# A change to a kernel

A Trainium2 kernel in Tile. Each change is traced through the code before it is run; then its result is given, and at the end why.

## The inputs

From the reference program:

~~~python
D_MODEL = 1024
BATCH = 1
SEQ = 2048
DEPTH = 1
HEAD_DIM = 64
N_ATTN_HEADS = 12
ATTN_WIDTH = N_ATTN_HEADS * HEAD_DIM
N_FOURIER_GROUPS = 4
FOURIER_GROUP_DIM = 64
FOURIER_WIDTH = N_FOURIER_GROUPS * FOURIER_GROUP_DIM
MIX_WIDTH = ATTN_WIDTH + FOURIER_WIDTH
IN_PROJ_WIDTH = 3 * ATTN_WIDTH + FOURIER_WIDTH
DILATED_PATTERNS = ((128, 1), (512, 4), (2048, 16))
N_REL_BUCKETS = 32
REL_MAX_DISTANCE = 1024
D_FF = 2816
CONV_WIDTH = 3
EPS = 1e-6
NEG_INF = -1e30
kernel_name = "hymba_dilated_fnet_convglu_block"
_first_inputs = setup_inputs
_narrow_inputs = setup_inputs
~~~

The reference program's inputs, by name, type and shape:

~~~text
x: float32 [1, 2048, 1024]
norm_mix_gain: float32 [1, 1024]
w_in: float32 [1, 1024, 2560]
attn_out_gain: float32 [1, 768]
rel_bias_table: float32 [32, 12]
fourier_w: float32 [1, 4, 64, 64]
fourier_b: float32 [1, 4, 64]
fourier_out_gain: float32 [1, 256]
w_out: float32 [1, 1024, 1024]
norm_ffn_gain: float32 [1, 1024]
w_gate: float32 [1, 1024, 2816]
w_val: float32 [1, 1024, 2816]
conv_w: float32 [1, 3, 2816]
conv_b: float32 [1, 2816]
w_down: float32 [1, 2816, 1024]
final_norm_gain: float32 [1024]
~~~

## The kernel

This version passes the check below. Parts that the changes do not touch are left out, as marked.

~~~python
import math
from contextlib import ExitStack
import numpy as np
import concourse.bass as bass
import concourse.tile as tile
import concourse.bass_isa as bass_isa
from concourse import mybir
F32 = mybir.dt.float32
F16 = mybir.dt.float16
BF16 = mybir.dt.bfloat16
I32 = mybir.dt.int32
AF = mybir.ActivationFunctionType
OP = mybir.AluOpType
AX = mybir.AxisListType.X
PSUM = bass.MemoryType.PSUM
DRAM = bass.MemoryType.DRAM
S = 2048
D = 1024
# ... lines 19 to 21 left out
KT = D // 128
AW = NH * HD
FW = 256
DFF = 2816
NF = DFF // 128
NK = NF // 2
EPS = 1e-6
# ... lines 29 to 33 left out
R_MIX, R_ATT, R_FOU, R_FFN, R_CW, R_CB = 0, 8, 14, 16, 24, 24 + 3 * NF
N_ROWS = R_CB + NF
def _shape_constants():
# ... lines 37 to 41 left out
    for b, (_, d) in enumerate(BRANCHES):
# ... lines 43 to 59 left out
    hi = tw.astype(np.float16)
    lo = (tw - hi.astype(np.float64)).astype(np.float16)
    dft = np.stack([hi, lo], 0).transpose(3, 2, 1, 0, 4).copy()
# ... lines 63 to 65 left out
    for k, m in enumerate((np.cos(a), np.sin(a))):
# ... lines 67 to 75 left out
def sub(ap, off, dims):
    return bass.AP(tensor=ap.tensor, offset=ap.offset + off, ap=dims)
class Block:
    def __init__(self, tc, io, dbg=None, pairs=NP, stop=None):
        self.tc, self.nc, self.io = tc, tc.nc, io
# ... lines 81 to 84 left out
    def all_max(self, amax, name, n=1):
        t = self.small.tile([128, n], F32, name=name + "_a")
        self.nc.gpsimd.partition_all_reduce(t, amax, 128, bass_isa.ReduceOp.absmax)
        return t
    def pow2(self, amax, up, name, n=1, reduced=False):
        nc, sm = self.nc, self.small
# ... lines 91 to 96 left out
        inv = sm.tile([128, n], F32, name=name + "_i")
        nc.vector.tensor_scalar(inv, p, 2.0 ** -up, None, op0=OP.mult)
        return s, inv
    def split(self, hi, lo, src, scale):
        nc = self.nc
        nc.scalar.activation(hi, src, AF.Copy, scale=scale)
        nc.vector.scalar_tensor_tensor(lo, src, scale, hi, op0=OP.mult, op1=OP.subtract)
    def split_w(self, hi, lo, src, scale):
        nc = self.nc
        nc.vector.tensor_scalar(src, src, scale, None, op0=OP.mult)
        nc.scalar.activation(hi, src, AF.Copy)
        nc.gpsimd.tensor_tensor(lo, src, hi, op=OP.subtract)
# ... lines 109 to 116 stand in the diff
            nc.vector.tensor_scalar(v, v, EPS, None, op0=OP.add)
        y = sm.tile([128, n], F32, name=name + "_y")
        nc.scalar.activation(y, v, AF.Sqrt)
        r = sm.tile([128, n], F32, name=name + "_r")
        nc.vector.reciprocal(r, y)
        t = sm.tile([128, n], F32, name=name + "_t")
        nc.vector.tensor_tensor(t, r, v, op=OP.mult)
        nc.vector.tensor_tensor(t, t, r, op=OP.mult)
        nc.vector.tensor_scalar(t, t, -0.5, 1.5, op0=OP.mult, op1=OP.add)
        nc.vector.tensor_tensor(r, r, t, op=OP.mult)
        return r
    def rsqrt(self, r, v, name):
        nc, sm = self.nc, self.small
        t = sm.tile([128, v.shape[-1]], F32, name=name + "_q")
        tt, ts = nc.vector.tensor_tensor, nc.vector.tensor_scalar
# ... lines 132 to 138 left out
    def mm3(self, out, lh, ll, rh, rl, first, last):
# ... lines 140 to 142 left out
        t.matmul(out, ll, rh, start=False, stop=last)
    def dma(self, dst, src):
        return self.nc.sync.dma_start(dst, src)
    def in_order(self, i0, i1=None):
        last = {}
        for i in self.nc.cur_bb.bb.instructions[i0:i1]:
            if i.engine in last:
                self.tc.add_manual_dep(i, last[i.engine].name, mybir.DependencyInfo(
                    mybir.DependencyClass.NoSync, mybir.DependencyReason.DATA), reason="order")
            last[i.engine] = i
    def run(self):
        tc, nc, io = self.tc, self.nc, self.io
        with ExitStack() as ctx:
            ec = ctx.enter_context
            self.const = ec(tc.tile_pool(name="const", bufs=1))
            self.dram = ec(tc.tile_pool(name="dram", bufs=1, space=DRAM))
            with self.pool("smK", 1) as self.small:
# ... lines 160 to 162 left out
            self.x2_d = self.dram.tile([S, D], F32, name="x2_d")
            self.wst = ec(self.pool("wst", 2))
            with ExitStack() as mid:
                ec = mid.enter_context
                with self.pool("smA", 3) as self.small:
# ... lines 168 to 172 left out
                self.gc = ctx.enter_context(self.pool("ga", 1))
                self.A0 = self.gc.tile([128, 7, 2, 4, 128], F16, name="A0")
                self.small = ec(self.pool("smB", 3))
                self.h2T = ec(self.pool("h2", 1)).tile([128, 2, KT, S], F16, name="h2T")
                self.out_proj()
                if self.stop == "x2":
# ... lines 179 to 181 left out
            with self.pool("smD", 3) as self.small:
                self.down()
    def pool(self, name, bufs, space=None, **kw):
        if space is None:
            return self.tc.tile_pool(name=name, bufs=bufs, reuse_waits="tile", **kw)
        return self.tc.tile_pool(name=name, bufs=bufs, space=space, reuse_waits="tile", **kw)
    def consts(self):
        nc, io, c = self.nc, self.io, self.const
# ... lines 190 to 194 left out
        for r0, n, key, off in ((R_MIX, 8, "norm_mix_gain", 0), (R_ATT, 6, "attn_out_gain", 0),
                                (R_FOU, 2, "fourier_out_gain", 0), (R_FFN, 8, "norm_ffn_gain", 0),
                                (R_CW, 3 * NF, "conv_w", 0), (R_CB, NF, "conv_b", 0)):
            nc.scalar.dma_start(rows[r0:r0 + n], sub(io[key], off, [[128, n], [1, 128]]))
        self.vec = c.tile([128, 128], F32, name="vec")
        with self.tc.tile_pool(name="psc", bufs=1, space=PSUM) as ps:
            t = ps.tile([128, 512], F32, name="t")
            nc.tensor.transpose(t[:, :128], rows, self.eye)
            nc.vector.tensor_copy(self.vec, t[:, :128])
        rp.release()
        vec = self.vec
        gm = c.tile([128, 4], F32, name="gm")
        for j, (a, b) in enumerate(((R_MIX, R_ATT), (R_ATT, R_FOU), (R_FOU, R_FFN), (R_FFN, R_CW))):
            nc.vector.tensor_reduce(gm[:, j:j + 1], vec[:, a:b], axis=AX, op=OP.max, apply_absolute_value=True)
# ... lines 209 to 211 left out
        sm = c.tile([128, 4], F32, name="sm")
# ... lines 213 to 218 left out
        for j, (a, b) in ((0, (R_MIX, R_ATT)), (1, (R_ATT, R_FFN)), (3, (R_FFN, R_CW))):
            nc.vector.tensor_scalar(self.gs[:, a:b], vec[:, a:b], sm[:, j:j + 1], None, op0=OP.mult)
    def load_w(self, src, col, width, row_w, kts, tag, up=13, split_pool=None, name=None):
        nc = self.nc
        st = self.wst.tile([128, kts, width], F32, name="wst_" + tag)
        nc.sync.dma_start(st, sub(src, col, [[row_w, 128], [128 * row_w, kts], [1, width]]))
        am = self.small.tile([128, 1], F32, name="am_" + tag)
        nc.vector.tensor_reduce(am, st.rearrange("p k n -> p (k n)"), axis=AX, op=OP.max, apply_absolute_value=True)
        s, inv = self.pow2(am, up, "w" + tag)
# ... lines 228 to 230 left out
    def to_T(self, rows_of, dst, kt0, kts, gcol, mk, n_t0, n_t):
        nc = self.nc
        for k in range(kts):
# ... lines 234 to 236 left out
            sl = slice(n_t0 * 128, (n_t0 + n_t) * 128)
            self.split(dst[:, 0, kt0 + k, sl], dst[:, 1, kt0 + k, sl], t[:, :n_t * 128],
                       self.gs[:, gcol + k:gcol + k + 1])
    def mixer(self):
        tc, nc, io = self.tc, self.nc, self.io
# ... lines 242 to 244 left out
        with ExitStack() as ctx:
# ... lines 246 to 249 left out
            with self.pool("fu", 1) as fu, self.pool("pv", 1) as pv, self.pool("psS", 1, PSUM) as self.ps:
# ... lines 251 to 272 left out
                with self.pool("fg", 1, side="right") as fg:
                    v1 = self.v_units(pv, 1)
# ... lines 275 to 291 left out
    def bias_vectors(self, bv):
        nc, io, c = self.nc, self.io, self.const
        if True:
# ... lines 295 to 301 left out
            for j in range(3):
                t = self.mmtile()
                sl = slice(j * 384, (j + 1) * 384)
# ... lines 305 to 314 left out
    def x_chunk(self, xr, c):
        nc, io = self.nc, self.io
        rows = []
        for j in range(4):
# ... lines 319 to 321 left out
            sq = xr.tile([128, D], BF16, name="sq", bufs=1)
            ss = self.small.tile([128, 1], F32, name="xss")
# ... lines 324 to 332 left out
    def values(self, pv, wv, j, t2s):
        nc, io, hT = self.nc, self.io, self.hT
        w, inv = wv
# ... lines 336 to 339 left out
        for t2 in t2s:
            o = self.mmtile()
            for a in range(2):
                tok = slice((2 * t2 + a) * 128, (2 * t2 + a + 1) * 128)
# ... lines 344 to 360 left out
    def qk_max(self, i):
        if i == 0:
            self.qk_m = self.small.tile([128, 2], F32, name="am_qk")
        self.nc.vector.tensor_reduce(self.qk_m[:, i:i + 1], self.qk_w[:, i].rearrange("p k n -> p (k n)"), axis=AX, op=OP.max,
                                     apply_absolute_value=True)
        if i:
            self.qk_m = self.all_max(self.qk_m, "wqk", 2)
    def qk_scale(self, p):
        nc, st = self.nc, self.qk_w
        s, inv = self.pow2(self.qk_m, 13, "wqk", 2, reduced=True)
# ... lines 371 to 393 left out
    def qk_units(self, p):
# ... lines 395 to 400 left out
        def part(c, i, k):
            sl = slice(c * 512, (c + 1) * 512)
# ... lines 403 to 408 left out
            hi = qp.tile([128, 512], F16, name="qkh", bufs=2)
            lo = qp.tile([128, 512], F16, name="qkl", bufs=2) if i == 0 else Kl[:, sl]
# ... lines 411 to 435 left out
        self.bias[p, b] = t
# ... lines 437 to 450 left out
    def plan(self, p):
        at = lambda n, fn: self.timers.setdefault(40 * p + n, []).append(fn)
        n = p + 1
        last = n == self.pairs
# ... lines 455 to 492 left out
    def attention(self, hT):
        nc, tc = self.nc, self.tc
        i0 = len(nc.cur_bb.bb.instructions)
        self.timers, self.pipe, self.R0, self.Ro, self.bias, self.vb = {}, [], {}, {}, {}, {}
# ... lines 497 to 504 left out
        for p in range(self.pairs):
# ... lines 506 to 508 left out
            for b in self.order(p):
                for R, groups, fin in self.batches(p, b):
                    for tiles, h, t0, done in groups:
# ... lines 512 to 519 left out
                        if p + 2 == self.pairs and count == 36:
                            assert next(fill, None) is None
                            hT.release()
                            self.wp = tc.alloc_tile_pool(name="wp", bufs=1, side="right", reuse_waits="tile")
# ... lines 524 to 604 left out
    def mixed(self, p, q4, Rs, e, eng, put):
        m = self.merge(p, Rs, e, eng)
        store = lambda: self.rows_dma(m.rearrange("p (t h) r -> p t h r", h=2), self.attn_d, p * 128, AW, 1, 0,
# ... lines 608 to 623 left out
        for pp, tt, dims, tok in parts:
# ... lines 625 to 631 left out
    def group(self, p, h, b, tiles, R, t0):
# ... lines 633 to 636 left out
        hs = slice(h * 64, h * 64 + 64)
# ... lines 638 to 655 left out
        (Tq, Kd, Kl), alpha, bias, vb = self.qk[p], self.al[p], self.bias[p, b], self.vb[p, b]
# ... lines 657 to 710 left out
        nc, sm = self.nc, self.small
# ... lines 712 to 721 left out
        nc, at, sm = self.nc, self.at, self.small
# ... lines 723 to 739 left out
    def fourier_in(self, wf, uT, c):
        sl = slice(c * 512, (c + 1) * 512)
# ... lines 742 to 748 left out
    def channel_map(self, xr):
        nc, io, sm = self.nc, self.io, self.small
# ... lines 751 to 766 left out
        cw = self.fu.tile([128, 2, 2, 2, 128], F16, name="cw")
        self.split(cw[:, 0], cw[:, 1], cwf, s[:, 0:1])
        self.cw, self.cinv = cw, self.const.tile([128, 1], F32, name="cinv")
        nc.vector.tensor_copy(self.cinv, cinv)
    def fourier(self, fp, uT, inv, fill):
        nc, io, sm = self.nc, self.io, self.small
        cw, cinv = self.cw, self.cinv
        self.kap = self.const.tile([128, 4], F32, name="kap")
        kp = self.kap[:, 0:1]
        nc.vector.tensor_tensor(kp, inv, cinv, op=OP.mult)
# ... lines 777 to 782 left out
        X = [G[:, r] for r in range(9)]
        Y = [None] + [G[:, 8 + r] for r in range(1, 8)]
        def residue(r, n):
# ... lines 786 to 789 left out
            tok = slice(r, S - 15 + r, 16)
# ... lines 791 to 799 left out
        A, B = OP.add, OP.subtract
        tt = nc.vector.tensor_tensor
# ... lines 802 to 816 left out
    def dft16(self, fp, X, Y):
        nc, io = self.nc, self.io
        tt = nc.vector.tensor_tensor
        stt = nc.vector.scalar_tensor_tensor
        ts = nc.vector.tensor_scalar
        A, B, M = OP.add, OP.subtract, OP.mult
# ... lines 823 to 831 left out
        tt(X[0], X[0], X[8], op=A)
# ... lines 833 to 843 left out
        def ends(s1, C, Sn):
            put(s1, C, Sn, B)
            put(16 - s1, C, Sn, A)
        tt(a, E[0], E[4], op=A)
        tt(b, E[0], E[4], op=B)
        tt(e, E[1], E[3], op=A)
        tt(f, E[1], E[3], op=B)
        tt(E[0], a, E[2], op=A)
        put(0, E[0], e, A)
        put(8, E[0], e, B)
        tt(a, a, E[2], op=B)
        tt(E[1], Mm[1], Mm[3], op=B)
        ends(4, a, E[1])
        stt(E[1], f, c, b, op0=M, op1=A)
        stt(E[3], f, -c, b, op0=M, op1=A)
        tt(e, Mm[1], Mm[3], op=A)
        stt(a, e, c, Mm[2], op0=M, op1=A)
        stt(b, e, c, Mm[2], op0=M, op1=B)
# ... lines 862 to 864 left out
        stt(g, O[2], c, O[0], op0=M, op1=A)
        stt(h, O[2], -c, O[0], op0=M, op1=A)
        ts(a, O[1], k1, None, op0=M)
        stt(a, O[3], k3, a, op0=M, op1=A)
# ... lines 869 to 871 left out
        tt(C1, g, a, op=A)
        tt(C7, g, a, op=B)
        tt(C3, h, b, op=A)
        tt(C5, h, b, op=B)
        g, h = X[8], X[7]
        stt(g, Pp[2], c, Y4, op0=M, op1=A)
        stt(h, Pp[2], c, Y4, op0=M, op1=B)
        ts(a, Pp[1], k3, None, op0=M)
        stt(a, Pp[3], k1, a, op0=M, op1=A)
        ts(b, Pp[1], k1, None, op0=M)
        stt(b, Pp[3], -k3, b, op0=M, op1=A)
        tt(e, a, g, op=A)
        ends(1, C1, e)
        tt(f, a, g, op=B)
        ends(7, C7, f)
        tt(Y[1], b, h, op=A)
        ends(3, C3, Y[1])
        tt(Y[2], b, h, op=B)
        ends(5, C5, Y[2])
    def out_weights(self, fp):
        nc, io, sm = self.nc, self.io, self.small
# ... lines 893 to 895 left out
        for n in range(2):
            st, am = [], sm.tile([128, 2], F32, name="am_o")
            for i in range(2):
                t = self.wst.tile([128, KT, 256], F32, name="wst_v")
                nc.sync.dma_start(t, sub(io["w_out"], n * 512 + i * 256, [[D, 128], [128 * D, KT], [1, 256]]))
                nc.vector.tensor_reduce(am[:, i:i + 1], t.rearrange("p k n -> p (k n)"), axis=AX, op=OP.max,
                                        apply_absolute_value=True)
                st.append(t)
            nc.vector.tensor_tensor(am[:, 0:1], am[:, 0:1], am[:, 1:2], op=OP.max)
            s, inv = self.pow2(am[:, 0:1], 13, "wo")
# ... lines 906 to 911 left out
    def fourier_out(self):
        nc, io, sm = self.nc, self.io, self.small
# ... lines 914 to 917 left out
        rows, stat = {}, {}
# ... lines 919 to 924 left out
        def squares(g, q):
            if q == 0:
                stat[g] = sm.tile([128, 8], F32, name="fss")
            for i in (2 * q, 2 * q + 1):
                sq = self.wp.tile([128, AW], F32, name="fo", bufs=2)
                nc.scalar.activation(sq[:, :FW], rows[8 * g + i], AF.Square, accum_out=stat[g][:, i:i + 1])
        def norm(g):
            ss = stat[g]
# ... lines 933 to 938 left out
        def scale(g, h):
            for i in range(4 * h, 4 * h + 4):
                t = rows[8 * g + i]
                nc.vector.tensor_scalar(t, t, stat[g][:, i:i + 1], None, op0=OP.mult)
        def turn(c, k):
# ... lines 944 to 948 left out
            sl = slice(c * 512, (c + 1) * 512)
# ... lines 950 to 1002 left out
    def square_rows(self, c):
        self.ss = self.small.tile([128, 4], F32, name="mss")
        for j in range(4):
            sq = self.wp.tile([128, AW], F32, name="fo", bufs=2)
            self.nc.scalar.activation(sq, self.rows[c][j], AF.Square, accum_out=self.ss[:, j:j + 1])
    def scale_rows(self, c):
        nc, sm, ss = self.nc, self.small, self.ss
# ... lines 1010 to 1019 left out
    def out_proj(self):
        tc, nc, io, sm = self.tc, self.nc, self.io, self.small
        with ExitStack() as ctx:
# ... lines 1023 to 1025 left out
            w, mTs, hs = self.wo, self.mTs, {}
            mk = lambda: ps.tile([128, 512], F32, name="tr", bufs=4)
            def project(c, j):
                mT = mTs[c]
                x = op.tile([128, D], F32, name="x2", bufs=2)
                p = op.tile([128, D], F32, name="p2", bufs=2)
                self.tok_dma(x, 4 * c + j, io["x"], D)
                self.tok_dma(p, 4 * c + j, self.p_d, D)
                js = slice(j * 128, (j + 1) * 128)
                for n in range(2):
                    ns = slice(n * 512, (n + 1) * 512)
# ... lines 1037 to 1041 left out
                self.tok_dma(x, 4 * c + j, self.x2_d, D, out=True)
                sq = op.tile([128, D], BF16, name="sq", bufs=1)
                ss = sm.tile([128, 1], F32, name="xss")
                nc.scalar.activation(sq, x, AF.Square, accum_out=ss)
                r = self.rstd(ss, D, "xr")
                h = op.tile([128, D], F32, name="h2", bufs=6)
                nc.vector.tensor_scalar(h, x, r, None, op0=OP.mult)
                hs.setdefault(c, []).append(h)
            def turned(c):
                for k in range(KT):
                    t = mk()
                    for j in range(4):
                        nc.tensor.transpose(t[:, j * 128:(j + 1) * 128], hs[c][j][:, k * 128:(k + 1) * 128], self.eye)
                    cuts = [(slice(0, 512), 512 * c - 64)]
                    if c == 0:
                        cuts = [(slice(0, 64), 0), (slice(64, 128), S - 64), (slice(128, 512), 64)]
                    for sl, t0 in cuts:
                        d = slice(t0, t0 + sl.stop - sl.start)
                        self.split(self.h2T[:, 0, k, d], self.h2T[:, 1, k, d], t[:, sl], self.gs[:, R_FFN + k:R_FFN + k + 1])
# ... lines 1061 to 1078 left out
    def glu(self):
        tc, nc, io = self.tc, self.nc, self.io
        H = S // 2
        self.a_d = self.dram.tile([NF, 128, S], F32, name="a_d")
        self.a_max = self.gc.tile([128, 3, NF], F32, name="a_max")
        nc.vector.memset(self.a_max[:, 2], 0.0)
        self.wmax = self.gc.tile([128, NF], F32, name="wmax")
        self.winv = self.gc.tile([128, NK], F32, name="winv")
        self.wscl = self.gc.tile([128, NK], F32, name="wscl")
        h = self.h2T
        with ExitStack() as ctx:
            ec = ctx.enter_context
            T = ec(self.pool("T", 1, side="right")).tile([128, 3, 2, 4, H], F16, name="T")
            gp = self.gp = ec(self.pool("gp", 1))
            ps = self.psC = ec(self.pool("psC", 1, PSUM))
            B = {"11": h[:, :, 0:4, :H], "12": h[:, :, 0:4, H:], "21": h[:, :, 4:8, :H], "22": h[:, :, 4:8, H:]}
            B.update(T1=T[:, 0], T2=T[:, 1], T3=T[:, 2], T4=B["12"])
            self.A1 = gp.tile([128, 7, 2, 4, 128], F16, name="A1")
            W = [self.W0, self.glu_weights(1, False)]
            def prod(n, a, b, first=True, last=True, again=False, halves=False):
                for cs in ((0,), (1,)) if halves else ((0, 1),):
                    for k in range(4):
                        for (x, y) in ((0, 0), (0, 1), (1, 0)):
                            for c in cs:
                                sl = slice(c * 512, (c + 1) * 512)
                                nc.tensor.matmul(bank[n][:, sl], A[:, a, x, k], B[b][:, y, k, sl],
                                                 start=first and k == 0 and (x, y) == (0, 0),
                                                 stop=last and k == 3 and x == 1, skip_group_check=again)
            A, inv = W[0]
            bank = {n: ps.tile([128, H], F32, name=n) for n in "XYZW"}
            for n, a, b in (("X", 0, 1), ("Z", 3, 2)):
                prod(n, a, "11", last=False)
                prod(n, b, "21", first=False)
            for n, a, b in (("Y", 0, 1), ("W", 3, 2)):
                prod(n, a, "12", last=False)
                prod(n, b, "22", first=False)
            go = ec(self.pool("go", 1))
            gt, val = [go.tile([128, S], F32, name=n) for n in ("gt", "val")]
            with self.pool("tt", 1) as tt:
                self.h_sums(tt, B)
            ga = ec(self.pool("gact", 1))
            for j in range(NF):
                if j:
                    gt, val = [go.tile([128, S], F32, name=n) for n in ("gt", "val")]
                else:
                    for n, d in (("X", gt[:, :H]), ("Y", gt[:, H:]), ("Z", val[:, :H]), ("W", val[:, H:])):
                        nc.scalar.activation(d, bank[n], AF.Copy)
                if j:
                    A, inv = W[j % 2]
                    bank = {n: ps.tile([128, H], F32, name=n) for n in "XYZW"}
                    p1 = ga.tile([128, H], F32, name="p1")
                    add, sub_ = OP.add, OP.subtract
                    tt_ = nc.vector.tensor_tensor
                    end = j == NF - 1
                    u1, u2 = gt[:, H:], val[:, H:]
                    prod("X", 0, "11")
                    nc.scalar.activation(p1, bank["X"], AF.Copy)
# ... lines 1136 to 1162 stand in the diff
                    self.down_first()
    def h_sums(self, tt, B):
        nc = self.nc
        H = S // 2
        v, g = nc.vector.tensor_tensor, nc.gpsimd.tensor_tensor
        A_, S_ = OP.add, OP.subtract
        b = [{n: [B[n][:, y, k] for y in range(2)] for n in B} for k in range(4)]
        def diff(x, y):
            t = tt.tile([128, H], F32, name="t", bufs=3)
            d = tt.tile([128, H], F32, name="d", bufs=2)
# ... lines 1173 to 1176 left out
        def out(dst, t, eng):
            nc.scalar.activation(dst[0], t, AF.Copy)
            eng(dst[1], t, dst[0], op=S_)
        for k in range(4):
            t1 = diff(b[k]["12"], b[k]["11"])
            t = tt.tile([128, H], F32, name="t", bufs=3)
# ... lines 1183 to 1190 left out
    def glu_weights(self, j, plain):
        nc, io, sm = self.nc, self.io, self.small
        f = self.wst.tile([128, KT, 256], F32, name="wst_v").rearrange("p (s k) n -> p s (k n)", s=4)
        for i, key, k0, n in ((0, "w_gate", 0, 8), (2, "w_val", 4, 4), (3, "w_val", 0, 4)):
            nc.sync.dma_start(f[:, i:i + n // 4].rearrange("p s (k n) -> p (s k) n", n=128),
                              sub(io[key], k0 * 128 * DFF + j * 128, [[DFF, 128], [128 * DFF, n], [1, 128]]))
        am = sm.tile([128, 2], F32, name="am_g")
        for i in range(2):
            nc.vector.tensor_reduce(am[:, i:i + 1], f[:, 2 * i:2 * i + 2].rearrange("p s n -> p (s n)"), axis=AX,
                                    op=OP.max, apply_absolute_value=True)
        s, inv = self.pow2(am, 12, "wg", 2)
        nc.vector.tensor_scalar(inv, inv, self.ginv[:, 3:4], None, op0=OP.mult)
        for i in range(2):
            nc.vector.tensor_scalar(f[:, 2 * i:2 * i + 2], f[:, 2 * i:2 * i + 2], s[:, i:i + 1], None, op0=OP.mult)
        A = (self.A1 if j % 2 else self.A0)
# ... lines 1206 to 1208 left out
            g = self.wst.tile([128, KT, 256], F32, name="wst_v").rearrange("p (s k) n -> p s (k n)", s=4)
            tt = nc.vector.tensor_tensor
            tt(g[:, 0], f[:, 3], f[:, 2], op=OP.add)
            tt(g[:, 1], g[:, 0], f[:, 0], op=OP.subtract)
            tt(g[:, 2], f[:, 0], f[:, 3], op=OP.subtract)
            tt(g[:, 3], f[:, 1], g[:, 1], op=OP.subtract)
            self.parts(A[:, :3], f[:, :3])
            self.parts(A[:, 3:], g)
        return A, inv
    def parts(self, dst, src):
# ... lines 1219 to 1253 stand in the diff
        nc.sync.dma_start(st, sub(self.io["w_down"], j * 128 * D, [[D, 128], [1, D]]))
        nc.vector.tensor_reduce(self.wmax[:, j:j + 1], st, axis=AX, op=OP.max, apply_absolute_value=True)
        if j == NF - 1:
            m = self.small.tile([128, NK], F32, name="am_d")
            nc.vector.tensor_tensor(m, self.wmax[:, :NK], self.wmax[:, NK:], op=OP.max)
            s, inv = self.pow2(m, 12, "wd", NK)
            nc.vector.tensor_copy(self.winv, inv)
            nc.vector.tensor_copy(self.wscl, s)
    def down_load(self, k):
        f = self.wst.tile([128, KT, 256], F32, name="wst_v").rearrange("p (s k) n -> p s (k n)", s=4)
        self.dma(f.rearrange("p (i s) n -> p i (s n)", i=2),
                 sub(self.io["w_down"], k * 128 * D, [[D, 128], [NK * 128 * D, 2], [1, D]]))
        return f
    def down_parts(self, k, f, o, b12):
        for d, src in ((o[:, 0], f[:, 0]), (b12, f[:, 1]), (o[:, 1:3], f[:, 2:])):
            if d is None:
                continue
            hi, lo = (d[:, 0], d[:, 1]) if len(d.shape) == 3 else (d[:, :, 0], d[:, :, 1])
            self.split(hi, lo, src, self.wscl[:, k:k + 1])
    def down_sums(self, f, g):
        tt = self.nc.gpsimd.tensor_tensor
# ... lines 1275 to 1278 left out
    def down_first(self):
# ... lines 1280 to 1288 left out
        sm = self.small
        am = sm.tile([128, NF], F32, name="a_m")
        nc.vector.tensor_tensor(am[:, :NF - 1], self.a_max[:, 0, :NF - 1], self.a_max[:, 1, :NF - 1], op=OP.max)
        nc.vector.tensor_tensor(am[:, :NK - 1], am[:, :NK - 1], am[:, NK:NF - 1], op=OP.max)
        _, ap = self.pow2(am[:, :NK], 0, "amx", NK)
        nc.vector.tensor_tensor(ap, ap, self.winv, op=OP.mult)
        r, q = [self.gc.tile([128, n], F32, name=f"a_q{n}") for n in (1, NK)]
        nc.vector.reciprocal(r, self.winv[:, NK - 1:])
        nc.vector.tensor_scalar(q, self.winv, r, None, op0=OP.mult)
        self.a_top, self.a_rel = self.gc.tile([128, 4], F32, name="a_top"), q
        nc.vector.tensor_reduce(self.a_top[:, 3:], ap, axis=AX, op=OP.max)
# ... lines 1300 to 1306 stand in the diff
            ps = ec(self.pool("psD", 1, PSUM))
            bank = lambda: ps.tile([128, 512], F32, name="d", bufs=8)
            half = lambda: dp.tile([128, 512], F32, name="half", bufs=3)
            other = lambda: dp.tile([128, 512], F32, name="other", bufs=2)
            tt, stt = nc.vector.tensor_tensor, nc.vector.scalar_tensor_tensor
            at = {}
            def load_a(k, i):
                at[k, i] = half()
                self.dma(at[k, i], self.a_d[k + NK * i][:, :512])
# ... lines 1316 to 1325 left out
            b12[0] = other().bitcast(F16).rearrange("p (x n) -> p x n", x=2)
            load_a(0, 0)
            load_a(0, 1)
            nc.scalar.activation(b12[0][:, 0], f[:, 1], AF.Copy)
# ... lines 1330 to 1332 left out
            nc.gpsimd.partition_all_reduce(top[:, :3], self.a_max[:, :, NF - 1], 128, bass_isa.ReduceOp.absmax)
            nc.gpsimd.tensor_tensor(b12[0][:, 1], f[:, 1], b12[0][:, 0], op=OP.subtract)
            nc.vector.tensor_reduce(top[:, 0:1], top, axis=AX, op=OP.max)
            top = top[:, 0:1]
            nc.vector.tensor_scalar(top.bitcast(I32), top.bitcast(I32), 0x7F800000, None, op0=OP.bitwise_and)
            C = self.gc.tile([128, 3], F32, name="a_C")
            nc.vector.tensor_scalar(C[:, 0:1].bitcast(I32), top.bitcast(I32), -1, (254 + 12) << 23, op0=OP.mult, op1=OP.add)
            sa = self.gc.tile([128, NK], F32, name="a_s")
            nc.vector.tensor_scalar(sa, self.a_rel, C[:, 0:1], None, op0=OP.mult)
            a = split_a(0, 0)
            w10 = self.winv[:, NK - 1:]
            nc.vector.tensor_scalar(C[:, 1:2], top, w10, 2.0 ** -12, op0=OP.mult, op1=OP.mult)
            nc.vector.tensor_scalar(C[:, 2:3], C[:, 1:2], -1.0, None, op0=OP.mult)
            unit, neg = C[:, 1:2], C[:, 2:3]
            def x_tile(t):
                x = dp.tile([128, D], F32, name="xd", bufs=2)
                self.dma(x, sub(self.x2_d, t * 128 * D, [[D, 128], [1, D]]))
                return x
            def square(xs):
# ... lines 1352 to 1358 stand in the diff
                    stt(x, x, r[:, i:i + 1], fg, op0=OP.mult, op1=OP.mult)
            def store(ts, xs):
                for t, x in zip(ts, xs):
                    self.dma(sub(io["out"], t * 128 * D, [[D, 128], [1, D]]), x)
            fs2 = {}
            steps = [(t, k) for t in range(4, S // 128, 2) for k in range(NK)]
            def load_f(g):
                f = self.wst.tile([128, KT, 256], F32, name="wst_v").rearrange("p (k s) n -> p k (s n)", k=2)
                fs2[g] = f = f.rearrange("p k (s n) -> p k s n", n=128)
                for i in range(2):
                    t, k = steps[2 * g + i]
                    self.dma(f[:, i, :4].rearrange("p (h s) n -> p h (s n)", h=2),
                             sub(self.a_d, k * 128 * S + t * 128, [[S, 128], [NK * 128 * S, 2], [1, 256]]))
            def sums_f(g):
                a21, a11, a22, a12, s1, s2, s3, s4 = [fs2[g][:, :, i] for i in range(8)]
                v = nc.gpsimd.tensor_tensor
                v(s1, a21, a22, op=OP.add)
                v(s2, s1, a11, op=OP.subtract)
                v(s3, a11, a21, op=OP.subtract)
                v(s4, a12, s2, op=OP.subtract)
            def split_f(n):
                k = steps[n][1]
# ... lines 1381 to 1385 left out
            o = [bank() for _ in range(8)]
            for k in range(NK):
                for i in range(2):
                    if i == 0:
                        nxt = split_a(k, 1)
                    elif k + 1 < NK:
# ... lines 1392 to 1394 left out
                    if k + 1 < NK:
                        load_a(k + 1, i)
                    r = [w[k][:, 1], w[k][:, 2]] if i else [w[k][:, 0], b12[k]]
                    for j in range(8):
                        js = slice((j // 2) * 128, (j // 2 + 1) * 128)
                        self.mm3(o[j], a[:, 0, js], a[:, 1, js], r[j % 2][:, 0], r[j % 2][:, 1],
                                 k == 0 and i == 0, k == NK - 1 and i == 1)
                    a = nxt
                    if i == 0 and k + 1 < NK:
                        b12[k + 1] = other().bitcast(F16).rearrange("p (x n) -> p x n", x=2)
# ... lines 1405 to 1408 left out
                    elif i == 0:
                        load_f(1)
                        sums_f(0)
                        fg = dp.tile([128, 4, 512], F32, name="sums").rearrange("p s n -> p (s n)")[:, :D]
                        self.dma(fg, sub(io["final_norm_gain"], 0, [[0, 128], [1, D]]))
                        x = [x_tile(t) for t in range(2)]
                    elif k + 1 < NK:
                        self.split(w[k + 1][:, 3:, 0], w[k + 1][:, 3:, 1], g, self.wscl[:, k + 1:k + 2])
                        if k + 3 < NK:
                            load_w(k + 3)
                        elif k + 3 == NK + 1:
                            load_f(0)
            def first(n):
                if n == 0:
                    late.extend([half(), half(), half(), other()])
                    for j in range(4):
                        ns = slice((j % 2) * 512, (j % 2 + 1) * 512)
                        y = x[j // 2][:, ns]
                        stt(y, o[j], unit, y, op0=OP.mult, op1=OP.add)
                        nc.scalar.activation(late[j], o[4 + j], AF.Copy, scale=unit)
                elif n == 1:
                    stat[0] = square(x)
                elif n == 2:
# ... lines 1432 to 1507 stand in the diff
    import concourse.bacc as bacc
    from concourse.bass_utils import run_bass_kernel_spmd
    nc = bacc.Bacc("TRN2", target_bir_lowering=False, num_devices=1)
    arrays, io = {}, {}
    named = {n: np.ascontiguousarray(inputs[n]) for n in _INS}
    named.update(_shape_constants())
    for n, a in named.items():
        arrays[n] = a
        io[n] = nc.dram_tensor(n, a.shape, mybir.dt.from_np(a.dtype), kind="ExternalInput").ap()
    io["out"] = nc.dram_tensor("out", (1, S, D), F32, kind="ExternalOutput").ap()
# ... lines 1518 to 1520 left out
~~~

## The check

Each version is built for the chip and then run in the instruction-level simulator with its race detector on. The run must end, and the outputs must be finite and agree with the reference within bounds. A version can fail by a data race, a semaphore race, a deadlock, NaN or inf, wrong values, a read of memory that it has not written, or a refusal by the build. The simulator fills memory that was never written with NaN and refuses most reads of bytes that still belong to an earlier tile. Tile gives a tile its slot at its first write; tiles of one tag take their slots in the order in which the code first writes them, while other ready work may be reordered; a deadlock over slots is found when the kernel is built.

## Change 1, to the kernel above

~~~diff
--- before.py
+++ after.py
@@ -109,8 +109,10 @@
     def rstd(self, ss, dim, name, unit2=None):
         nc, sm = self.nc, self.small
         n = ss.shape[-1]
-        v = sm.tile([128, n], F32, name=name + "_v")
-        if unit2 is None:
+        v = sm.tile([128, n], F32, name=name + "_v") if dim else ss
+        if dim is None:
+            pass
+        elif unit2 is None:
             nc.vector.tensor_scalar(v, ss, 1.0 / dim, EPS, op0=OP.mult, op1=OP.add)
         else:
             nc.vector.tensor_scalar(v, ss, unit2, 1.0 / dim, op0=OP.mult, op1=OP.mult)
@@ -1136,27 +1138,38 @@
                     prod("Y", 4, "T2")
                     tt_(u1, bank["Y"], p1, op=add)
                     prod("X", 1, "21", first=False, again=True)
+                    if end:
+                        self.ordered = len(nc.cur_bb.bb.instructions)
+                        t, cw = ga.tile([128, S], F32, name="act"), self.conv_w(j, inv)
                     nc.scalar.activation(gt[:, :H], bank["X"], AF.Copy)
                     prod("Z", 3, "T1")
                     tt_(u1, bank["Z"], u1, op=add)
+                    if end:
+                        self.gate(j, t, gt, cw, 0, H - 1)
                     prod("W", 6, "22")
                     tt_(u1, bank["W"], u1, op=add)
+                    if end:
+                        self.gate(j, t, gt, cw, H - 1, S)
+                        nc.scalar.activation(t[:, H:], t[:, H:], AF.Copy, scale=inv[:, 1:2])
                     prod("Y", 5, "T3", first=False, again=True)
                     tt_(u2, bank["Y"], p1, op=add)
-                    c22 = p1 if end else u2
                     if end:
-                        tt_(c22, bank["Z"], u2, op=add)
+                        tt_(p1, bank["Z"], u2, op=add)
+                        nc.gpsimd.tensor_tensor(p1, p1, t[:, H:], op=OP.mult)
                     prod("W", 2, "T4", halves=end)
                     if end:
                         for c in range(2):
                             sl = slice(c * 512, (c + 1) * 512)
                             tt_(val[:, sl], u2[:, sl], bank["W"][:, sl], op=sub_)
+                            self.value(j, c, t, val, inv, sl, sl)
+                        self.value(j, 2, None, p1, inv, slice(0, H), slice(H, S))
                     else:
                         tt_(val[:, :H], u2, bank["W"], op=sub_)
-                        tt_(c22, bank["Z"], u2, op=add)
+                        tt_(u2, bank["Z"], u2, op=add)
                 if j + 2 < NF:
                     W[j % 2] = self.glu_weights(j + 2, False)
-                self.glu_act(ga, j, gt, val[:, :H], c22 if j else val[:, H:], inv)
+                if j < NF - 1:
+                    self.glu_act(ga, j, gt, val, inv)
                 for i in range(j + 1 if j else 0, min(j + 2, NF)):
                     self.down_scale(gp, i)
                 if j == NF - 2:
@@ -1219,35 +1232,31 @@
         hi, lo = [dst[:, :, x].rearrange("p s k n -> p s (k n)") for x in range(2)]
         self.nc.scalar.activation(hi, src, AF.Copy)
         self.nc.gpsimd.tensor_tensor(lo, src, hi, op=OP.subtract)
-    def glu_act(self, go, j, gt, v0, v1, inv):
-        nc, sm = self.nc, self.small
-        H = S // 2
-        cw = sm.tile([128, 3], F32, name="cw3")
-        nc.vector.tensor_scalar(cw, self.vec[:, R_CW + j:R_CB:NF], inv[:, 0:1], None, op0=OP.mult)
+    def conv_w(self, j, inv):
+        cw = self.small.tile([128, 3], F32, name="cw3")
+        self.nc.vector.tensor_scalar(cw, self.vec[:, R_CW + j:R_CB:NF], inv[:, 0:1], None, op0=OP.mult)
+        return cw
+    def gate(self, j, t, gt, cw, a, b):
+        nc = self.nc
+        stt = nc.vector.scalar_tensor_tensor
+        nc.scalar.activation(t[:, a:b], gt[:, a:b], AF.Identity, scale=cw[:, 1:2],
+                             bias=self.vec[:, R_CB + j:R_CB + j + 1])
+        a1, b1 = max(a, 1), min(b, S - 1)
+        stt(t[:, a1:b], gt[:, a1 - 1:b - 1], cw[:, 0:1], t[:, a1:b], op0=OP.mult, op1=OP.add)
+        stt(t[:, a:b1], gt[:, a + 1:b1 + 1], cw[:, 2:3], t[:, a:b1], op0=OP.mult, op1=OP.add)
+        nc.scalar.activation(t[:, a:b], t[:, a:b], AF.Silu)
+    def value(self, j, x, t, v, inv, sl, tok):
+        nc = self.nc
+        if t is not None:
+            nc.vector.scalar_tensor_tensor(v[:, sl], v[:, sl], inv[:, 1:2], t[:, tok], op0=OP.mult, op1=OP.mult)
+        nc.vector.tensor_reduce(self.a_max[:, x, j:j + 1], v[:, sl], axis=AX, op=OP.max, apply_absolute_value=True)
+        self.dma(self.a_d[j][:, tok], v[:, sl])
+    def glu_act(self, go, j, gt, val, inv):
         t = go.tile([128, S], F32, name="act")
-        stt = nc.vector.scalar_tensor_tensor
-        if j < NF - 1:
-            nc.scalar.activation(t, gt, AF.Identity, scale=cw[:, 1:2], bias=self.vec[:, R_CB + j:R_CB + j + 1])
-            stt(t[:, 1:], gt[:, :S - 1], cw[:, 0:1], t[:, 1:], op0=OP.mult, op1=OP.add)
-            stt(t[:, :S - 1], gt[:, 1:], cw[:, 2:3], t[:, :S - 1], op0=OP.mult, op1=OP.add)
-            nc.scalar.activation(t, t, AF.Silu)
-            cuts = [(v1, H, 0, H), (v0, 0, 0, H)]
-        else:
-            for a, b in ((0, H - 1), (H - 1, S)):
-                nc.scalar.activation(t[:, a:b], gt[:, a:b], AF.Identity, scale=cw[:, 1:2],
-                                     bias=self.vec[:, R_CB + j:R_CB + j + 1])
-                a1, b1 = max(a, 1), min(b, S - 1)
-                stt(t[:, a1:b], gt[:, a1 - 1:b - 1], cw[:, 0:1], t[:, a1:b], op0=OP.mult, op1=OP.add)
-                stt(t[:, a:b1], gt[:, a + 1:b1 + 1], cw[:, 2:3], t[:, a:b1], op0=OP.mult, op1=OP.add)
-                nc.scalar.activation(t[:, a:b], t[:, a:b], AF.Silu)
-            nc.scalar.activation(t[:, H:], t[:, H:], AF.Copy, scale=inv[:, 1:2])
-            nc.gpsimd.tensor_tensor(v1, v1, t[:, H:], op=OP.mult)
-            cuts = [(v0, 0, 0, 512), (v0, 0, 512, H), (v1, H, 0, H)]
-        for x, (v, t0, a, b) in enumerate(cuts):
-            if j < NF - 1 or t0 == 0:
-                stt(v[:, a:b], v[:, a:b], inv[:, 1:2], t[:, t0 + a:t0 + b], op0=OP.mult, op1=OP.mult)
-            nc.vector.tensor_reduce(self.a_max[:, x, j:j + 1], v[:, a:b], axis=AX, op=OP.max, apply_absolute_value=True)
-            nc.sync.dma_start(self.a_d[j][:, t0 + a:t0 + b], v[:, a:b])
+        self.gate(j, t, gt, self.conv_w(j, inv), 0, S)
+        for x in (1, 0):
+            hs = slice(x * S // 2, (x + 1) * S // 2)
+            self.value(j, x, t, val, inv, hs, hs)
     def down_scale(self, gp, j):
         nc = self.nc
         st = gp.tile([128, D], F32, name="dws")
@@ -1300,7 +1309,6 @@
         nc.vector.tensor_scalar(self.a_top[:, 3:], self.a_top[:, 3:], r, None, op0=OP.mult)
     def down(self):
         tc, nc, io, sm = self.tc, self.nc, self.io, self.small
-        i0 = len(nc.cur_bb.bb.instructions)
         with ExitStack() as ctx:
             ec = ctx.enter_context
             dp = ec(self.pool("dp", 1))
@@ -1352,7 +1360,7 @@
                 ss = sm.tile([128, 2], F32, name="xss")
                 for i, x in enumerate(xs):
                     nc.scalar.activation(other().bitcast(BF16), x, AF.Square, accum_out=ss[:, i:i + 1])
-                return ss
+                return ss[:, :len(xs)]
             def scale(ss, xs):
                 r = self.rstd(ss, D, "xr")
                 for i, x in enumerate(xs):
@@ -1432,76 +1440,105 @@
                     scale(stat[0], x)
                 elif n == 3:
                     store((0, 1), x)
+                elif n == 4:
                     x[:] = [x_tile(t) for t in (2, 3)]
-                elif n == 7:
+                elif n == 6:
                     for j in range(4):
                         ns = slice((j % 2) * 512, (j % 2 + 1) * 512)
                         y = x[j // 2][:, ns]
-                        nc.gpsimd.tensor_tensor(y, y, late[j], op=OP.add)
+                        tt(y, y, late[j], op=OP.add)
+                    stat[0] = square(x)
+                elif n == 7:
+                    scale(stat[0], x)
                 elif n == 8:
-                    stat[0] = square(x)
-                elif n == 9:
-                    scale(stat[0], x)
                     store((2, 3), x)
             late, stat = [], {}
             def pair(n, t, x, p):
                 if n == 0:
-                    p1, p6, p7, p5, p3, p2, p4 = p
-                    lo, hi = slice(0, 512), slice(512, 1024)
-                    x2, x1 = x
-                    add = lambda d, u: nc.gpsimd.tensor_tensor(d, d, u, op=OP.add)
-                    onto = lambda d, q, s=unit, v=None: stt(d, q, s, d if v is None else v, op0=OP.mult, op1=OP.add)
-                    u = half()
-                    nc.scalar.activation(u, p1, AF.Copy, scale=unit)
-                    add(x1[:, lo], u)
-                    v = half()
-                    onto(v, p6, unit, u)
-                    add(x1[:, hi], v)
-                    z = half()
-                    onto(z, p7, unit, v)
-                    add(x2[:, hi], z)
-                    add(x2[:, lo], z)
-                    onto(x1[:, hi], p5)
-                    onto(x1[:, hi], p3)
-                    onto(x2[:, hi], p5)
-                    onto(x1[:, lo], p2)
-                    onto(x2[:, lo], p4, neg)
-                elif n == 1:
+                    c[:] = combine(p, [half(), half(), half(), other()])
+                    for i, d in enumerate(c):
+                        y = x[1 - i // 2][:, (i % 2) * 512:(i % 2 + 1) * 512]
+                        nc.gpsimd.tensor_tensor(y, y, d, op=OP.add)
+                elif n == 2:
                     stat[0] = square(x)
-                elif n == 2:
+                elif n == 3:
                     scale(stat[0], x)
-                elif n == 3:
+                elif n == 4:
                     store((t, t + 1), x)
+            c = []
+            def combine(p, d, x=None):
+                p1, p6, p7, p5, p3, p2, p4 = p
+                onto = lambda d, q, v, s=unit: stt(d, q, s, v, op0=OP.mult, op1=OP.add)
+                u, v, z, y = d
+                nc.scalar.activation(u, p1, AF.Copy, scale=unit)
+                onto(v, p6, u)
+                onto(z, p7, v)
+                onto(y, p5, z)
+                onto(v, p5, v)
+                if x is not None:
+                    nc.gpsimd.tensor_tensor(z, z, x, op=OP.add)
+                onto(v, p3, v)
+                onto(u, p2, u)
+                onto(z, p4, z, neg)
+                return [u, v, z, y]
             def last(t, x, p):
-                pair(0, t, x, p)
+                lo, hi = slice(0, 512), slice(512, 1024)
                 x2, x1 = x
-                ss = square((x1, x2))
-                scale(ss, (x1, x2))
-                store((t + 1, t), (x1, x2))
+                p1, p6, p7, p5, p3, p2, p4 = p
+                onto = lambda d, q, v, s=unit: stt(d, q, s, v, op0=OP.mult, op1=OP.add)
+                u, v, z = half(), half(), half()
+                nc.scalar.activation(u, p1, AF.Copy, scale=unit)
+                onto(v, p6, u)
+                add = lambda d, q: nc.gpsimd.tensor_tensor(d, d, q, op=OP.add)
+                add(x1[:, lo], u)
+                onto(z, p7, v)
+                add(x1[:, hi], v)
+                add(x2[:, hi], z)
+                add(x2[:, lo], z)
+                onto(x1[:, hi], p5, x1[:, hi])
+                onto(x1[:, hi], p3, x1[:, hi])
+                onto(x2[:, hi], p5, x2[:, hi])
+                onto(x1[:, lo], p2, x1[:, lo])
+                ss = sm.tile([128, 4], F32, name="xsl")
+                sq = other().bitcast(BF16)
+                nc.scalar.activation(sq[:, :512], x2[:, hi], AF.Square, accum_out=ss[:, 1:2])
+                nc.vector.tensor_scalar(ss[:, 1:2], ss[:, 1:2], 1.0 / D, EPS, op0=OP.mult, op1=OP.add)
+                onto(x2[:, lo], p4, x2[:, lo], neg)
+                nc.scalar.activation(sq[:, 512:], x2[:, lo], AF.Square, accum_out=ss[:, 0:1])
+                tt(x2, x2, fg, op=OP.mult)
+                stt(ss[:, 0:1], ss[:, 0:1], 1.0 / D, ss[:, 1:2], op0=OP.mult, op1=OP.add)
+                r = self.rstd(ss[:, 0:1], None, "xr")
+                nc.scalar.activation(x2[:, lo], x2[:, lo], AF.Copy, scale=r)
+                nc.vector.tensor_scalar(x2[:, hi], x2[:, hi], r, None, op0=OP.mult)
+                for sl, q in ((hi, nc.sync), (lo, nc.scalar)):
+                    q.dma_start(sub(io["out"], t * 128 * D + sl.start, [[D, 128], [1, 512]]), x2[:, sl])
+                ss = square([x1])
+                scale(ss, [x1])
+                store([t + 1], [x1])
             prods = ((0, 0), (4, 4), (5, 5), (3, 3), (6, 2), (2, 1), (1, 6))
             ends = first
             for n, (t, k) in enumerate(steps):
+                if n % 2 and n // 2 + 2 < len(steps) // 2:
+                    load_f(n // 2 + 2)
                 if k == 0:
                     ends(0)
                 if n + 1 < len(steps):
                     nxt = split_f(n + 1)
+                if n % 2 == 0 and n // 2 + 1 < len(steps) // 2:
+                    sums_f(n // 2 + 1)
                 if k:
                     ends(k)
-                if n % 2 and n // 2 + 2 < len(steps) // 2:
-                    load_f(n // 2 + 2)
-                if n % 2 == 0 and n // 2 + 1 < len(steps) // 2:
-                    sums_f(n // 2 + 1)
+                if k == (6 if t > 4 else 9):
+                    xs = [x_tile(t + i) for i in range(2)]
                 if k == 0:
                     p = [bank() for _ in range(7)]
                 for i, (l, r) in enumerate(prods):
                     self.mm3(p[i], a[:, l, 0], a[:, l, 1], w[k][:, r, 0], w[k][:, r, 1], k == 0, k == NK - 1)
                 a = nxt
                 if k == NK - 1:
-                    x = [x_tile(t + i) for i in range(2)]
-                if k == NK - 1:
-                    ends = lambda m, t=t, x=x, p=p: pair(m, t, x, p)
-            last(t, x, p)
-        self.in_order(i0)
+                    ends = lambda m, t=t, x=xs, p=p: pair(m, t, x, p)
+            last(t, xs, p)
+        self.in_order(self.ordered)
 _INS = ["x", "norm_mix_gain", "w_in", "attn_out_gain", "rel_bias_table", "fourier_w", "fourier_b", "fourier_out_gain",
         "w_out", "norm_ffn_gain", "w_gate", "w_val", "conv_w", "conv_b", "w_down", "final_norm_gain"]
 def kernel(**inputs):
~~~

### Trace

1. Hunks, in order.
- `rstd`: `dim=None` makes `v` the passed `ss` and skips the mean/EPS step.
- `glu` tail for `j = 21`: `act` and `cw3` are made earlier, `gate` goes between products and `value` after the last one, `p1` holds the last quarter, and `self.ordered` is recorded.
- `glu_act` splits into `conv_w`, `gate`, `value`; `a_max` columns and `a_d` ranges are touched.
- `down`: `i0` goes; `square` returns `ss[:, :len(xs)]`.
- `first`: loads move to n=4, adds to n=6 (now on VectorE), square 6, scale 7, store 8.
- `pair`/`combine`/`last`: tags `half` (3), `other` (2), `xd` (2), new `xsl` [128,4].
- Step loop: `load_f` and `sums_f` move ahead of `ends`; `x_tile` goes to k=9 or 6; `in_order(self.ordered)`.

2. `rstd`. With `dim=D` the path is the old one: `v` is allocated and `elif unit2 is None` fills it. The line `tensor_scalar(v, v, EPS, ...)` stays inside `else`. With `None`, the only call is `rstd(ss[:, 0:1], None, "xr")`, n=1, so `xr_y`, `xr_r`, `xr_t` are [128,1] beside [128,2] tiles of those tags; a tag takes its largest shape. Later lines only read `v`.

3. Gate at the seam, H=1024. Does `gate(j, t, gt, cw, 0, H - 1)` read the unfinished upper half of `gt`? The three reads are `gt[0:1023]`, `gt[0:1022]` (a1=1) and `gt[1:1024]` (b1=1023). All lie below 1024, written by `activation(gt[:, :H], bank["X"], AF.Copy)` just before. `gate(H-1, S)` reads `gt[1023:2048]`, `gt[1022:2047]` and, with b1=2047, `gt[1024:2048]`. It is emitted after `tt_(u1, bank["W"], u1, op=add)`, the last write of `u1 = gt[:, H:]`. The two calls write `t[0:1023]` and `t[1023:2048]`, so `t` is full before any `value`.

4. Last values. `p1` is read by `tt_(u2, bank["Y"], p1)`, then overwritten with Z+u2, then multiplied on GpSimd by `t[:, H:]`, already scaled by `inv[:, 1:2]`. All are SBUF, so GpSimd touches no PSUM. `value(j, 2, None, p1, inv, slice(0, H), slice(H, S))` skips the multiply, writes `a_max[:, 2, 21]` and stores tokens 1024..2047. For c=0,1 `val[:, sl]` is u2−W, multiplied by `t[:, sl]` and `inv`, written to `a_max[:, 0/1, 21]`. That is the three columns `partition_all_reduce(top[:, :3], self.a_max[:, :, NF - 1], ...)` reads. Does bank W get overwritten early? `prod("W", 2, "T4")` follows the `u1` read in code and Tile holds that WAR.

5. Ordinary j. The halves are `slice(1024, 2048)` for x=1 and `slice(0, 1024)` for x=0. Formerly the upper half had column 0; `down_first` takes the max of both columns, so the swap is neutral. `val[:, H:]` is `u2`, which now gets Z+u2 directly, or the copy of bank W for j=0. The call `if j < NF - 1` leaves j=21 to the inline form, so nothing runs twice.

6. `in_order` now starts inside `glu`. Could it close a cycle? Its edges run from each instruction to the previous one in the list on the same engine, so they agree with program order. A cycle would need a data or slot wait on something later in the program. Slots are then the places to test.

7. `xd`, 2 slots. Tiles 0,1 are loaded in the `o` loop and stored at n=3; tiles 2,3 are loaded at n=4 and stored at n=8; tiles 4,5 are loaded at t=4, k=9, after `ends(9)`. For t=6 the previous pair stores at n=4 and the new load is at k=6. At t=14 the tiles 14,15 are loaded at k=6, after pair t=12 stored. `ends = lambda m, t=t, x=xs, p=p` binds the old list before `xs` changes. Each load follows the last reader.

8. `wst_v`, 2 slots, in the step loop. At n=1 `load_f(2)` takes the slot of group 0, whose last reader is `split_f(1)`, issued at n=0. At n=11 `load_f(7)` takes group 5's, whose last is `split_f(11)` at n=10. The last load is g=32 at n=61. `sums_f(g+1)` at n=2g needs `load_f(g+1)`: group 1 comes from the `o` loop, group 7 is loaded at n=11 and summed at n=12. `split_f(14)` at n=13 follows. No read precedes its write, and no load waits on something later.

9. `half` and `other`. `late` holds three halves and one other from n=0 to n=6. `square` at n=1 writes two `other` tiles in turn, each with no later reader, so the single spare slot serves both. `combine` writes three halves and one other at pair 0; the GpSimd adds read them in that same call. `last` takes three halves and one `other` after those adds. No tile is held past a request that needs its slot.

10. PSUM banks. `ends(0)` emits every read of `o` or of the previous `p` before `p = [bank() for _ in range(7)]`. Eight slots therefore rotate behind earlier reads.

11. `combine` arithmetic, tiles x2=t, x1=t+1. u=p1; v=u+p6; z=v+p7; y=z+p5; then v+=p5+p3, u+=p2, z−=p4. y is taken before z changes, and z before v changes. The adds go to `x[1 - i // 2]`: u to x1 lo, v to x1 hi, z to x2 lo, y to x2 hi. This matches the removed sums. Each `stt` has one PSUM tensor, within the limit of one PSUM input that the Trainium skill's PSUM page gives for VectorE. The optional `x` is never passed.

12. `last` for t=14. x2 hi gets z then p5; x2 lo gets z then −p4; x1 lo gets u, p2; x1 hi gets v, p5, p3. Is the variance right? `ss[:,1]` becomes sum_hi/D+EPS, and `stt` forms sum_lo/D plus that: the mean plus EPS once. Both squares read x2 before `tt(x2, x2, fg, op=OP.mult)`, so gain does not enter. Each half is then scaled by r and stored at `t*128*D + sl.start`, 512 wide, on two issuing queues with disjoint bytes. x1 takes `square([x1])`, whose result is narrowed to column 0, so the unwritten column 1 is not read. Columns 2,3 of `xsl` are not read either. `sq` as BF16 is 1024 wide, cut in two.

13. `first`: the VectorE adds at n=6 use SBUF `late[j]` on x[j//2] from n=4, then square 6, scale 7, store 8. Order closes inside the same list. New `c` is assigned before any `pair` call. Space growth is only `xsl`, small; the full total cannot be formed as several pool lines are left out.

14. The riskiest new access is the early `gate` over `gt[:, :H]` while `u1` is unfinished; b1=1023 keeps its reads below column 1024. The widened ordering follows program order, and in the step loop every slot handed over had its last accessor earlier. No fault was found; the forecast is a pass, with the left-out `split_f` and space lines as the remaining uncertainty.

Verdict before the run: it passes the check (chance of passing: 84 in 100).

### Result

The version passed the check.

## Why change 1 passed

A near version read memory that it had not written, or went out of bounds:

~~~text
RuntimeError: Attempt to read data for sbuf tensor xss_24138 (id: 2030) accessed memory that's potentially conflicting with
  - xss_23502 (line 1360, 
~~~

From that version to this one:

~~~diff
--- before.py
+++ after.py
@@ -1361,5 +1361,5 @@
                 for i, x in enumerate(xs):
                     nc.scalar.activation(other().bitcast(BF16), x, AF.Square, accum_out=ss[:, i:i + 1])
-                return ss
+                return ss[:, :len(xs)]
             def scale(ss, xs):
                 r = self.rstd(ss, D, "xr")
@@ -1500,5 +1500,5 @@
                 onto(x2[:, hi], p5, x2[:, hi])
                 onto(x1[:, lo], p2, x1[:, lo])
-                ss = sm.tile([128, 4], F32, name="xss")
+                ss = sm.tile([128, 4], F32, name="xsl")
                 sq = other().bitcast(BF16)
                 nc.scalar.activation(sq[:, :512], x2[:, hi], AF.Square, accum_out=ss[:, 1:2])
~~~

The place most easily broken is the tail of `last`, where `square([x1])` makes `ss = sm.tile([128, 2], F32, name="xss")` but, with one row tile, writes only column 0 through `accum_out=ss[:, i:i + 1]`. `return ss[:, :len(xs)]` hands `scale` just that column, so `rstd(ss, D, "xr")` has n = 1 and reads nothing unwritten.

The near version returned the whole `ss`. There `tensor_scalar(v, ss, 1.0 / dim, EPS, ...)` reads both columns, and column 1 of the new tile still holds bytes of an earlier `xss` tile in the rotating slots. The message reports a read of `xss_24138` conflicting with `xss_23502`, whose quoted line 1360 is the `xss` allocation in `square`. The message does not name the reading instruction; likely it is that `tensor_scalar`.

The rule comes from the stated check, that most reads of bytes still belonging to an earlier tile are refused, and the message applies it. The other differing line renames the [128,4] tile of `last` to `xsl`, which takes it out of the `xss` rotation. All columns read from that tile are written first, so the narrowing is the line that removes the unwritten read; each edit alone was not run. In the version before the change, every `square` call passed two tiles, so both columns were written.

On a chip. No chip run of this version is shown, and a pass in the simulator leaves that open.

The trace in hindsight. The forecast was right. Step 12 decided it: `square([x1])` "is narrowed to column 0, so the unwritten column 1 is not read".

Step 9 is false in "`last` takes three halves and one `other`": `last` takes two, `sq = other().bitcast(BF16)` and one inside `square([x1])`. The tag has two slots, and neither tile has a reader after its squares.

Step 14 named the early `gate` as riskiest; its index check is correct. The near run failed at the `xss` read instead.

Step 8 rested on the left-out body of `split_f`, and step 13 on left-out pool lines. The pass settles both doubts, space and slot order, for the build and the simulator.

To carry over. When a helper that fills one column per list item is called with a shorter list, check that the view it returns covers only the columns written, since later operations read the full width of that view.
